# A change to a kernel

A Trainium2 kernel in raw Bass. Each change is traced through the code before it is run; then its result is given, and at the end why.

## The inputs

From the reference program:

~~~python
D_MODEL = 1024
BATCH = 1
SEQ = 1024
DEPTH = 1
MIX_WIDTH = D_MODEL // 2
HG_KEY_DIM = 128
HG_HEADS = MIX_WIDTH // HG_KEY_DIM
HG_VAL_DIM = MIX_WIDTH // HG_HEADS
HG_KEY_WIDTH = HG_HEADS * HG_KEY_DIM
HG_WIDTH = HG_HEADS * HG_VAL_DIM
HG_CHUNK = 64
DIFF_HEAD_DIM = 64
DIFF_HEADS = MIX_WIDTH // (2 * DIFF_HEAD_DIM)
DIFF_QK_WIDTH = DIFF_HEADS * 2 * DIFF_HEAD_DIM
DIFF_V_WIDTH = DIFF_HEADS * 2 * DIFF_HEAD_DIM
Q_BLOCK = 128
IN_WIDTH = 2 * HG_KEY_WIDTH + 2 * HG_WIDTH + 2 * DIFF_QK_WIDTH + 2 * DIFF_V_WIDTH + 2 * D_MODEL
RMS_EPS = 1e-6
kernel_name = "hybrid_hgrn2_diffattn_gated_block"
_drawn_inputs = setup_inputs
def setup_inputs(seed: int = 0) -> dict:
    key = jax.random.key(seed)
    ks = jax.random.split(key, 20)
    f32 = jnp.float32
    n = lambda k, shape, s: jax.random.normal(k, shape, f32) * s
    return {
        "x": n(ks[0], (BATCH, SEQ, D_MODEL), 1.0),
        "c": n(ks[1], (BATCH, D_MODEL), 1.0),
        "w_ada": n(ks[2], (DEPTH, D_MODEL, 3 * D_MODEL), D_MODEL ** -0.5),
        "b_ada": n(ks[3], (DEPTH, 3 * D_MODEL), 0.01),
        "g_pre": 1.0 + n(ks[4], (DEPTH, D_MODEL), 0.02),
        "g_post": 1.0 + n(ks[5], (DEPTH, D_MODEL), 0.02),
        "w_in": n(ks[6], (DEPTH, D_MODEL, IN_WIDTH), D_MODEL ** -0.5),
        "lb_logits": n(ks[7], (DEPTH + 1, HG_KEY_WIDTH), 0.5),
        "hg_norm_gain": 1.0 + n(ks[8], (DEPTH, HG_WIDTH), 0.02),
        "lambda_q1": n(ks[9], (DEPTH, DIFF_HEAD_DIM), 0.1),
        "lambda_k1": n(ks[10], (DEPTH, DIFF_HEAD_DIM), 0.1),
        "lambda_q2": n(ks[11], (DEPTH, DIFF_HEAD_DIM), 0.1),
        "lambda_k2": n(ks[12], (DEPTH, DIFF_HEAD_DIM), 0.1),
        "diff_norm_gain": 1.0 + n(ks[13], (DEPTH, DIFF_V_WIDTH), 0.02),
        "w_branch_a": n(ks[14], (DEPTH, HG_WIDTH, D_MODEL), HG_WIDTH ** -0.5),
        "w_branch_b": n(ks[15], (DEPTH, DIFF_V_WIDTH, D_MODEL), DIFF_V_WIDTH ** -0.5),
        "w_out": n(ks[16], (DEPTH, D_MODEL, D_MODEL), D_MODEL ** -0.5),
    }
def setup_inputs(seed=0):
    import zlib
    import numpy as np
    out = dict(_drawn_inputs(seed))
    spreads = {}
    factors = {'b_ada': 3.826,
     'g_pre': 3.243,
     'g_post': 13.595,
     'hg_norm_gain': 31.342,
     'lambda_q1': 27.691,
     'lambda_k1': 41.558,
     'lambda_k2': 37.352,
     'diff_norm_gain': 38.007,
     'lambda_q2': 8.0}
    for name, (base, spread) in spreads.items():
        noise = np.random.default_rng([zlib.crc32(name.encode()), seed]).standard_normal(out[name].shape)
        drawn = base * np.exp(spread * noise) if base else spread * noise
        out[name] = __import__('jax').numpy.asarray(drawn.astype(out[name].dtype))
    for name, factor in factors.items():
        out[name] = (out[name] * factor).astype(out[name].dtype)
    return out
~~~

## The kernel

This version passes the check below. Parts that the changes do not touch are left out, as marked.

~~~python
from contextlib import ExitStack
import numpy as np
import concourse.bass as bass
from concourse import mybir
ALU = mybir.AluOpType
ACT = mybir.ActivationFunctionType
AX_X = mybir.AxisListType.X
F32 = mybir.dt.float32
F32R = mybir.dt.float32r
I32 = mybir.dt.int32
P = 128
D = 1024
S = 1024
KT = D // P
NT = S // P
HALF = 512
HEADS = 4
# ... lines 18 to 20 left out
LAM_INIT = 0.8 - 0.6 * 1.0
# ... lines 22 to 27 left out
RS_HALF = 2.0 ** -6
# ... lines 29 to 33 left out
PROD = 7
STEPS = GROUPS * PROD
ROUND = 4 * PROD
M1, M2, M6, M5, M7, M3, M4 = range(PROD)
# ... lines 38 to 58 left out
def act_reads(n):
    return sum((m % PROD) in COPIED for m in range(n + 1))
def dve_reads(n):
    return sum((m % PROD) in ADDED for m in range(2 * PROD, n + 1))
SLOTS = 2 * STEPS
ROUND_SLOTS = 2 * ROUND
ROWS = [7, 6, 5, 4, 3, 2, 1, 0]
QK_AT = [2, 7, 12, 17, 22, 27, 32, 36]
EXP_AT = [4, 9, 14, 19, 24, 29, 34, 37]
COMB_AT = [6, 11, 16, 21, 26, 31, 35, 39]
# ... lines 69 to 76 stand in the diff
VT_AT, KT_AT, ST_AT, O_AT, SSA_AT = (21, 26), (50, 51), (53, 54), (56, 57), (61, 63)
CLIPA_AT, SQA_AT, OVERA_AT, ROOTA_AT, FINA_AT = (58, 59), (59, 60), (63, 70), (73, 73), (75, 76)
# ... lines 79 to 88 stand in the diff
        s = m - ROUND_SLOTS * (h + 1)
        for name, at in (("dvt", DVT_AT), ("ssb", SSB_AT)):
            out += [(name, h, z) for z in range(2) if s == at[z]]
        for p, i in enumerate(ROWS):
# ... lines 93 to 96 left out
            out += [("tr", h, 2 * i + half) for half, at in enumerate(TR_AT[p]) if s == at]
    for h in range(HEADS):
        s = m - ROUND_SLOTS * h
        if s in LEV_AT:
            out.append(("lev", h, LEV_AT.index(s)))
# ... lines 102 to 116 left out
    return sum(x[0] in names for x in ORDER[:AT[u]])
def y_act(u):
    return before(u, [k for k, e in BANK_Y.items() if e == "act"])
def y_dve(u):
    return before(u, [k for k, e in BANK_Y.items() if e == "dve"])
# ... lines 122 to 129 left out
def build(nc, x, c, w_ada, b_ada, g_pre, g_post, w_in, lb_logits, hg_norm_gain, lambda_q1, lambda_k1,
          lambda_q2, lambda_k2, diff_norm_gain, w_branch_a, w_branch_b, w_out, out):
    ctx = ExitStack()
    with ctx:
# ... lines 134 to 140 left out
        ADA_AT = [[8 + kk / 2 for kk in range(KT)], [12 + kk / 2 for kk in range(KT)],
                  [4 + kk for kk in range(KT)]]
        ada = [[block_at(f"ada{p}_{kk}", ADA_AT[p][kk], (b - a) / 4) for kk in range(KT)]
               for p, (a, b) in enumerate(PIECES)]
        acc = block_at("acc", 36, 2)
        sq_x = block_at("sq_x", 38)
        x_in = block_at("x_in", 20, 8)
# ... lines 148 to 158 left out
        sc = block_at("sc", 39)
# ... lines 160 to 179 left out
        Y_AT = [36, 38, 40, 41, 43, 37, 39, 42]
        y = [block_at(f"y{m}", Y_AT[m]) for m in range(KT)]
        y_lo = [block_at(f"y_lo{m}", Y_AT[m], 1, F32R) for m in range(KT)]
        sb = [block_at(f"sb{m}", 44 + m) for m in range(KT)]
        y_hi = [block_at(f"y_hi{m}", 44 + m, 1, F32R) for m in range(KT)]
# ... lines 185 to 204 left out
        ident = small("ident", P)
        causal = small("causal", P)
        ones = small("ones", P)
# ... lines 208 to 213 left out
        c_col, b_mod, b_gate = col(KT), col(2 * KT), col(KT)
        pre_col, post_col = col(KT), col(KT)
        gain_a, gain_b, lb_raw = col(HEADS), col(HEADS), col(2 * HEADS)
        VECS = used[0]
        vec_cols = cols[:, 0:VECS]
        c_sig, c_silu, gate_col = col(KT), col(KT), col(KT)
# ... lines 220 to 227 left out
        ss_o, r_o, t_o = col(NT), col(NT), col(1)
        assert used[0] <= 256
        o_dram = [nc.dram_tensor(f"o_kept{b}", [HEADS, P, S], F32).ap() for b in "ab"]
        pj = [ctx.enter_context(nc.psum_tensor(f"pj{n}", [P, HALF], F32)) for n in range(2)]
        sp = ctx.enter_context(nc.psum_tensor("sp", [P, 2, 1024], F32))
        bx = ctx.enter_context(nc.psum_tensor("bx", [P, HALF], F32))
        by = ctx.enter_context(nc.psum_tensor("by", [P, HALF], F32))
        def sem(name):
            return ctx.enter_context(nc.semaphore(name))
        s_small = sem("s_small")
        s_vect = sem("s_vect")
        s_vec = sem("s_vec")
        s_lam = sem("s_lam")
        s_xl = [sem(f"s_xl{n}") for n in range(NT)]
        s_ada = [[sem(f"s_ada{p}_{kk}") for kk in range(KT // 2)] for p in range(2)]
        s_const = sem("s_const")
        s_sigc = sem("s_sigc")
# ... lines 245 to 247 left out
        s_rx = sem("s_rx")
        s_rsq = sem("s_rsq")
        s_xna, s_xnb = sem("s_xna"), sem("s_xnb")
        s_xtr = sem("s_xtr")
        s_xt = sem("s_xt")
        s_acc = sem("s_acc")
        s_modp = sem("s_modp")
        s_mod = sem("s_mod")
        s_lb = sem("s_lb")
        s_gain = sem("s_gain")
        s_dv = sem("s_dv")
        s_b, s_bh, s_bl = sem("s_b"), sem("s_bh"), sem("s_bl")
# ... lines 260 to 266 left out
        s_wlo = sem("s_wlo")
        s_first = sem("s_first")
        s_proj = sem("s_proj")
# ... lines 270 to 299 left out
        s_bro = sem("s_bro")
        s_ysum = sem("s_ysum")
        s_wo = [sem(f"s_wo{n}") for n in range(KT)]
# ... lines 303 to 309 stand in the diff
        s_gps = sem("s_gps")
        s_gp = sem("s_gp")
        s_gb = sem("s_gb")
# ... lines 313 to 324 left out
        ctx.enter_context(nc_ok)
        block = ctx.enter_context(nc.Block())
        mod_bank = sp[:, 1, HALF:2 * HALF]
# ... lines 328 to 334 stand in the diff
        def home(g, j, half):
            name, n = tile_of(g, j)
# ... lines 337 to 348 left out
        def _(sp_):
            def load_w(g):
                for m in range(4):
# ... lines 352 to 354 left out
                    sp_.dma_start(w_raw[g % 2][m][:, :].rearrange("p (k n) -> p k n", k=4),
                                  w_in_v[:, 4 * kh:4 * kh + 4, base:base + P]).then_inc(s_wq[g % 2][m], 16)
            def load_wb(m):
                b, mm = divmod(m, KT)
                if m >= 2:
                    sp_.wait_ge(s_wblo, m - 1)
                src = (w_branch_a if b == 0 else w_branch_b)[0].rearrange("(k p) n -> p k n", p=P)
                sp_.dma_start(wb_raw[m % 2][:, :].rearrange("p (k n) -> p k n", k=HEADS),
                              src[:, :, mm * P:(mm + 1) * P]).then_inc(s_wb[m % 2], 16)
            def load_half(g, kh):
                for j in range(2):
                    name, n = tile_of(g, j)
                    base = BASE[name] + P * n
# ... lines 368 to 383 stand in the diff
                sp_.dma_start(lam_in[:, n, :], t.to_broadcast([P, 64])).then_inc(s_lam, 16)
            for g in range(2, GROUPS):
                sp_.wait_ge(s_wlo, 6 if g == 2 else use(PROD * (g - 1)))
                load_w(g)
                if g == 3:
                    sp_.wait_ge(s_bl, 16)
                    sp_.wait_ge(s_t4, 1)
                    sp_.wait_ge(s_t3, 1)
                    for kk in range(KT):
                        if kk >= 4:
                            sp_.wait_ge(s_agd, kk - 3)
                        sp_.dma_start(ada_g[kk % 4][:, :],
                                      w_ada[0, kk * P:(kk + 1) * P, 2 * D:3 * D]).then_inc(s_agl[kk % 4], 16)
                r, pair = divmod(g, 4)
                if pair == 3 and 1 <= r <= HEADS:
                    sp_.wait_ge(s_oah, 2 * r)
                    sp_.dma_start(o_dram[0][r - 1], oa[:, :]).then_inc(s_kept[0], 16)
# ... lines 401 to 441 left out
        def _(pool):
# ... lines 443 to 523 left out
            def wb_low(m):
# ... lines 525 to 528 left out
                pool.tensor_tensor(wb_lo[z][:, :], wb_raw[z][:, :], wb_hi[z][:, :].bitcast(F32),
                                   ALU.subtract).then_inc(s_wblo, 1)
            def wo_low(kk):
# ... lines 532 to 539 stand in the diff
                    wo_low(m - 6)
            pool.wait_ge(s_y2f, NT)
# ... lines 542 to 544 left out
        def _(pe):
            def unit(u):
# ... lines 547 to 555 left out
                if name == "qk":
# ... lines 557 to 562 left out
                    for c0 in range(0, w, HALF):
                        c1_ = min(c0 + HALF, w)
                        for m in range(2):
                            rows = slice(64 * m, 64 * m + 64)
                            last = pe.matmul(sp[:, m, c0:c1_], dq[rows, i * P:(i + 1) * P], dk[rows, c0:c1_],
# ... lines 568 to 571 left out
                if name == "tr":
                    i, half = divmod(n, 2)
                    pe.wait_ge(s_comb, row_no(h, i) + 1)
                    for kk in range(4 * half, min(i + 1, 4 * half + 4)):
                        last = pe.transpose(bx[:, (kk % 4) * P:(kk % 4 + 1) * P], p0[i % 2][:, kk * P:(kk + 1) * P],
                                            ident[:, :])
                elif name == "pv":
                    i = n
                    pe.wait_ge(s_xa, x_act(("tr", h, 2 * i + (i >= 4))) + 1)
                    for kk in range(i + 1):
                        last = pe.matmul(by[:, 0:P], va_tok[:, kk * P:(kk + 1) * P], at[:, kk * P:(kk + 1) * P],
                                         start=(kk == 0), stop=(kk == i))
                elif name in ("vt", "dvt"):
# ... lines 585 to 588 left out
                    for kk in range(4):
                        cc = 4 * n + kk
                        last = pe.transpose(bx[:, kk * P:(kk + 1) * P], stage[:, cc * P:(cc + 1) * P], ident[:, :])
                elif name == "lev":
# ... lines 593 to 599 left out
                    for cc in range(NT):
                        for z in range(2):
                            zs = slice(cc * P + 64 * z, cc * P + 64 * z + 64)
                            zp = slice(64 * z, 64 * z + 64)
                            if n == 0:
                                last = pe.matmul(by[zp, cc * 64:(cc + 1) * 64], k[:, zs], q[:, zs], start=True, stop=True)
                            elif n < 7:
                                qv = q[:, zs].rearrange("p (b s j) -> p b s j", s=2, j=LEVELS[n - 1])[:, :, 1, :]
                                last = pe.matmul(by[zp, cc * 32:(cc + 1) * 32], k[:, zs], qv, start=True, stop=True)
                            elif z == 0:
                                last = pe.matmul(by[zp, cc * 64:(cc + 1) * 64], k[:, zs],
                                                 q[:, cc * P + 64:(cc + 1) * P], start=True, stop=True)
                elif name == "kt":
                    pe.wait_ge(s_upd, 8 * h + 8)
                    for kk in range(4):
                        cc = 4 * n + kk
                        last = pe.transpose(by[:, kk * P:(kk + 1) * P], k[:, cc * P:(cc + 1) * P], ident[:, :])
                elif name == "st":
                    pe.wait_ge(s_ya, y_act(("kt", h, n)) + 1)
                    for cc in range(4 * n, min(4 * n + 4, NT - 1)):
                        cs = slice(cc * P, (cc + 1) * P)
                        last = pe.matmul(by[:, (cc % 4) * P:(cc % 4 + 1) * P], kt[:, cs], v_tok[:, cs], start=True, stop=True)
                elif name == "o":
                    pe.wait_ge(s_yd, y_dve(("st", h, 1)) + 1)
                    for cc in range(4 * n, 4 * n + 4):
                        cs = slice(cc * P, (cc + 1) * P)
                        dst = by[:, (cc % 4) * P:(cc % 4 + 1) * P]
                        last = pe.matmul(dst, v_tok[:, cs], sc[:, cs], start=True, stop=(cc == 0))
                        if cc > 0:
                            last = pe.matmul(dst, st[:, (cc - 1) * P:cc * P], q[:, cs], start=False, stop=True)
                elif name == "ssa":
                    pe.wait_ge(s_sqa, 2 * h + n + 1)
                    last = pe.matmul(by[:, :], ones[:, :], k[:, n * HALF:(n + 1) * HALF], start=True, stop=True)
                elif name == "ssb":
                    pe.wait_ge(s_sqb, 2 * h + n + 1)
                    last = pe.matmul(bx[:, :], ones[:, :], (sig, p1)[n][:, 0:HALF], start=True, stop=True)
                last.then_inc(s_unit[name], 1)
            pe.wait_ge(s_const, N_IDENT)
            pe.wait_ge(s_small, 7 * 16)
# ... lines 639 to 666 stand in the diff
                v = 4 * kh + j
                bank, wh, wl = first_banks[j][th], w_hi[slot(v)][:, ks], w_lo[slot(v)][:, ks]
                m = ((M1, M7), (M2, M3))[kh][th]
                first, last = kh == 0 and kk == 0, kh == 1 and kk == 3
# ... lines 671 to 681 stand in the diff
                for j in range(4):
                    if kk == 0:
                        pe.wait_ge(s_wlo, j + 1)
# ... lines 685 to 710 stand in the diff
                        unit(u)
                j, th, kk = 2 + n // 8, n // 4 % 2, n % 4
                if n % 8 == 0:
                    pe.wait_ge(s_wlo, 5 + j)
                last = first_product(j, 1, th, kk)
                if kk == 3:
                    last.then_inc(s_proj if th else s_first, 1)
            def product(n, half):
                g, m = divmod(n, PROD)
                v = use(n)
                if half == 0:
# ... lines 722 to 727 left out
                    pe.wait_ge(s_wlo, v + 1)
                    if g == 2 and m in (M6, M5, M7, M4):
                        pe.wait_ge(s_blo[m], 1)
                fresh = m in (M1, M2, M5)
                for kk in (2 * half, 2 * half + 1):
                    ks = slice(kk * P, (kk + 1) * P)
                    bank, wh, wl = pj[n % 2], w_hi[slot(v)][:, ks], w_lo[slot(v)][:, ks]
                    pe.matmul(bank[:, :], wh, part(b_hi[m], kk), start=(fresh and kk == 0), stop=False, skip_group_check=True)
                    pe.matmul(bank[:, :], wh, part(b_lo[m], kk), start=False, stop=False, skip_group_check=True)
                    last = pe.matmul(bank[:, :], wl, part(b_hi[m], kk), start=False, stop=(kk == 3), skip_group_check=True)
# ... lines 738 to 744 stand in the diff
                    last.then_inc(s_gps, 1)
                for u in units(m):
# ... lines 747 to 750 left out
            def branch(n):
# ... lines 752 to 765 left out
                for h in range(HEADS):
# ... lines 767 to 771 left out
                    last = pe.matmul(bank[:, :], wb_lo[z][:, hs], o_hi[b][:, os_], start=False, stop=(h == HEADS - 1))
                last.then_inc(s_unit["br"], 1)
            for n in range(4 * KT):
                branch(n)
                if n == 16:
                    pe.wait_ge(s_pja, act_reads(STEPS - 1))
                    pe.wait_ge(s_pjd, dve_reads(STEPS - 1))
                    for e in range(KT):
                        last = pe.matmul(pj[e // 4][:, (e % 4) * P:(e % 4 + 1) * P], gate_col[:, e:e + 1].to_broadcast([P, P]),
                                         ident[:, :], start=True, stop=True)
                    last.then_inc(s_gb, 1)
            for t in range(NT - 1):
                if t >= 2:
# ... lines 785 to 791 stand in the diff
                        for n in range(2):
                            last = pe.matmul(sp[:, t % 2, n * HALF:(n + 1) * HALF], lhs, part(rhs[kk], n),
                                             start=(kk == 0 and lhs is yh and rhs is wo_hi),
                                             stop=(kk == KT - 1 and lhs is yl))
                last.then_inc(s_y2, 1)
            for n in range(2):
                pe.wait_ge(s_y2f, NT - 2)
                for kk in range(KT):
                    yh, yl = (b[kk][:, (NT - 1) * P:NT * P] for b in (y_hi, y_lo))
                    for lhs, rhs in ((yh, wo_hi), (yh, wo_lo), (yl, wo_hi)):
                        last = pe.matmul(sp[:, 1, n * HALF:(n + 1) * HALF], lhs, part(rhs[kk], n),
                                         start=(kk == 0 and lhs is yh and rhs is wo_hi),
                                         stop=(kk == KT - 1 and lhs is yl))
                last.then_inc(s_y2, 1)
        @block.scalar
        def _(act):
# ... lines 808 to 812 left out
            def square(t):
                act.wait_ge(s_xl[t], 16)
                if t:
                    act.wait_ge(s_ssx, t)
                act.activation(sq_x[:, :], x_in[:, t * D:(t + 1) * D], ACT.Square,
                               accum_out=ss_x[:, t:t + 1]).then_inc(s_ssx, 1)
            def root(half):
                act.wait_ge(s_rx, half + 1)
                r = r_x[:, 4 * half:4 * half + 4]
                act.activation(r, r, ACT.Sqrt, scale=RS_HALF * RS_HALF).then_inc(s_rsq, 1)
            def scale_x(t):
                x_t = x_in[:, t * D:(t + 1) * D]
                act.activation(x_t, x_t, ACT.Copy, scale=r_x[:, t:t + 1]).then_inc(s_xnb, 1)
            def x_out(n):
                half, kk = divmod(n, KT)
                act.wait_ge(s_xtr, n + 1)
                act.activation(part(xq[kk // 4][half], kk % 4), xt_bank[n], ACT.Copy).then_inc(s_xt, 1)
            HI_OF = ((M1, M7), (M2, M3))
            def affine(e):
                kh, th, kk = e // 8, e // 4 % 2, e % 4
                t = part(xq[kh][th], kk)
                act.wait_ge(s_xt, KT * th + 4 * kh + kk + 1)
                act.activation(t, t, ACT.Identity, scale=mod_s[:, 4 * kh + kk:4 * kh + kk + 1],
                               bias=mod_b[:, 4 * kh + kk:4 * kh + kk + 1]).then_inc(s_b, 1)
            def block_high(e):
                kh, th, kk = e // 8, e // 4 % 2, e % 4
                act.wait_ge(s_b, e + 1)
                act.activation(part(b_hi[HI_OF[kh][th]], kk), part(xq[kh][th], kk), ACT.Copy).then_inc(s_bh, 1)
            def blocks(e0, e1):
                affine(e0)
                for e in range(e0 + 1, e1):
# ... lines 844 to 884 stand in the diff
                if th:
                    act.wait_ge(s_proj, 5 + j)
                else:
                    act.wait_ge(s_first, j + 1)
                act.activation(part((f, q, stage, gate_a)[j], th), first_banks[j][th], ACT.Copy).then_inc(s_pja, 1)
            def sum_high(m, raw):
                act.activation(b_hi[m][:, :], raw[:, :], ACT.Copy).then_inc(s_bhi[m], 1)
            def event(n):
# ... lines 893 to 896 left out
                act.wait_ge(s_proj, use(n) + 1)
# ... lines 898 to 1034 left out
            def wb_high(m):
                z = m % 2
                act.wait_ge(s_wb[z], 16 * (m // 2 + 1))
                if m >= 2:
                    act.wait_ge(s_unit["br"], 2 * (m - 1))
                act.activation(wb_hi[z][:, :], wb_raw[z][:, :], ACT.Copy).then_inc(s_wbhi, 1)
# ... lines 1041 to 1044 left out
            for m in range(2 * PROD, SLOTS + 2):
# ... lines 1046 to 1097 left out
                if m in SUM_HIGH_AT:
                    e = SUM_HIGH_AT[m]
                    if e == M6:
                        act.wait_ge(s_t2, 4)
                    elif e == M5:
                        act.wait_ge(s_t1, 4)
                    elif e == M7:
# ... lines 1105 to 1109 left out
                    act.wait_ge(s_lamd, 1)
                    act.activation(lam_exp, lam_sum, ACT.Exp).then_inc(s_lame, 1)
                if m == 2 * (STEPS - PROD + M2 + 3):
# ... lines 1113 to 1120 stand in the diff
                    act.wait_ge(s_unit["br"], 16)
                act.activation(wo_hi[kk][:, :], wo_raw[kk][:, :], ACT.Copy).then_inc(s_wohi, 1)
            for n in range(4 * KT):
                if n % 2 == 0 and 2 <= n < 4 * KT - 2:
                    wb_high(n // 2 + 1)
# ... lines 1126 to 1131 left out
                if n == 18:
                    act.wait_ge(s_gb, 1)
                    act.activation(gp_row[:, 0:HALF], pj[0][:, :], ACT.Copy)
                    act.activation(gp_row[:, HALF:D], pj[1][:, :], ACT.Copy).then_inc(s_gpr, 1)
# ... lines 1136 to 1148 left out
            for n in range(2):
                act.wait_ge(s_y2, NT + n)
                act.wait_ge(s_y2s, NT - 1 + n)
                act.activation(sq_o[:, 0:HALF], sp[:, 1, n * HALF:(n + 1) * HALF], ACT.Square,
                               accum_out=(ss_o[:, NT - 1:NT], t_o)[n]).then_inc(s_y2s, 1)
            root_o(NT - 1)
        @block.vector
        def _(dve):
            seq = [0]
            def then(ins):
                seq[0] += 1
                ins.then_inc(s_dv, 1)
                dve.wait_ge(s_dv, seq[0])
            dve.wait_ge(s_vect, 1)
# ... lines 1163 to 1172 stand in the diff
                then(dve.tensor_scalar(ss_x[:, ts], ss_x[:, ts], RS / D, EPS * RS, ALU.mult, ALU.add))
                dve.reciprocal(r_x[:, ts], ss_x[:, ts]).then_inc(s_rx, 1)
            def scale_x(t):
                x_t = x_in[:, t * D:(t + 1) * D]
                dve.tensor_scalar(x_t, x_t, r_x[:, t:t + 1], None, ALU.mult).then_inc(s_xna, 1)
            def add_ada(p, kk):
                a, b = PIECES[p]
# ... lines 1180 to 1189 stand in the diff
                a, b = PIECES[p]
                dve.wait_ge(s_modp, p + 1)
                psum = mod_bank[:, 0:2 * KT].rearrange("p (z e) -> p z e", z=2)
                then(dve.tensor_tensor(mod_both[:, :, a:b], psum[:, :, a:b], b_both[:, :, a:b], ALU.add))
                dve.scalar_tensor_tensor(out=mod_s[:, a:b], in0=mod_1[:, a:b], scalar=1.0, in1=pre_col[:, a:b], op0=ALU.add,
                                         op1=ALU.mult).then_inc(s_mod, 1)
            LO_OF = ((M1, M7), (M2, M3))
            def block_low(e):
                kh, th, kk = e // 8, e // 4 % 2, e % 4
                m = LO_OF[kh][th]
                dve.wait_ge(s_bh, e + 1)
                dve.tensor_tensor(part(b_lo[m], kk), part(xq[kh][th], kk), part(b_hi[m], kk).bitcast(F32),
# ... lines 1202 to 1240 stand in the diff
            dve.wait_ge(s_t1, 4)
            for kk in range(4):
                block_low(12 + kk)
            for kk in range(4):
                dve.tensor_tensor(part(b_raw[M6], kk), part(xq[1][1], kk), part(b_raw[M5], kk), ALU.subtract).then_inc(s_t2, 1)
            dve.wait_ge(s_t2, 4)
            dve.tensor_tensor(b_raw[M4][:, :], xq[1][0][:, :], b_raw[M6][:, :], ALU.subtract).then_inc(s_t4, 1)
            dve.wait_ge(s_proj, 4)
            dve.tensor_tensor(b_raw[M7][:, :], xq[1][1][:, :], xq[0][1][:, :], ALU.subtract).then_inc(s_t3, 1)
            def sum_low(m, raw):
                dve.wait_ge(s_bhi[m], 1)
                dve.tensor_tensor(b_lo[m][:, :], raw[:, :], b_hi[m][:, :].bitcast(F32), ALU.subtract).then_inc(s_blo[m], 1)
            dve.wait_ge(s_gain, 1)
            dve.wait_ge(s_sigc, 3)
            dve.wait_ge(s_const, N_CONST)
# ... lines 1256 to 1306 left out
            def unit(u):
# ... lines 1308 to 1316 left out
                elif name == "lev":
                    dve.wait_ge(s_unit["lev"], 8 * h + n + 1)
                    if n == 0:
                        if h:
                            dve.wait_ge(s_unit["o"], 2 * h)
                        for z in range(2):
# ... lines 1323 to 1326 left out
                            ins = dve.tensor_tensor(dst, src, eye.to_broadcast([64, NT, 64]), ALU.mult)
# ... lines 1328 to 1349 left out
                elif name == "st":
# ... lines 1351 to 1355 left out
                    for cc in range(4 * n, min(4 * n + 4, NT - 1)):
# ... lines 1357 to 1359 left out
                        else:
                            ins = dve.scalar_tensor_tensor(out=dst, in0=st[:, (cc - 1) * P:cc * P], scalar=f128_[:, cc:cc + 1],
# ... lines 1362 to 1397 left out
            for m in range(2 * PROD, SLOTS + 2):
# ... lines 1399 to 1411 left out
                if m < SLOTS:
# ... lines 1413 to 1419 left out
                for h, e in recurrence(m, FINA_AT):
                    dve.wait_ge(s_rta, 2 * h + e + 1)
                    finish(part(oa, e), part(rms, e), gain_a[:, h:h + 1], part(gate_a, e), s_oah)
                for h, e in attention(m, CLIPB_AT):
                    clip_b(h, e)
# ... lines 1425 to 1432 stand in the diff
                    else:
                        dve.wait_ge(s_agd, kk)
                        dve.scalar_tensor_tensor(out=acc_g[:, :], in0=ada_g[kk % 4][:, :], scalar=c_silu[:, kk:kk + 1],
                                                 in1=acc_g[:, :], op0=ALU.mult, op1=ALU.add).then_inc(s_agd, 1)
                if m in SUM_LOW_AT:
                    sum_low(SUM_LOW_AT[m], b_raw[SUM_LOW_AT[m]])
                if m == 47:
                    dve.wait_ge(s_lam, 64)
                    then(dve.tensor_tensor(lam_in[:, 0, :], lam_in[:, 0, :], lam_in[:, 1, :], ALU.mult))
                    then(dve.tensor_tensor(lam_in[:, 2, :], lam_in[:, 2, :], lam_in[:, 3, :], ALU.mult))
                    dve.reduce_sum(lam_sum[:, 0:1], lam_in[:, 0, :], AX_X)
                    dve.reduce_sum(lam_sum[:, 1:2], lam_in[:, 2, :], AX_X).then_inc(s_lamd, 1)
                if m == 61:
# ... lines 1446 to 1452 stand in the diff
                if m == 2 * (STEPS - PROD + M6 + 3):
                    o_low(0)
            o_low(1)
            def y_low(m):
                dve.wait_ge(s_yhi, m + 1)
                dve.tensor_tensor(y_lo[m][:, :], y[m][:, :], y_hi[m][:, :].bitcast(F32),
                                  ALU.subtract).then_inc(s_ylo, 1)
            for n in range(4 * KT):
# ... lines 1461 to 1469 left out
                if b == 0:
                    dve.tensor_tensor(part(y[m], half), bank[:, :], part(y[m], half), ALU.mult).then_inc(s_bro, 1)
                else:
# ... lines 1473 to 1479 stand in the diff
                if t == NT - 1:
                    dve.wait_ge(s_y2s, NT + 1)
                    then(dve.tensor_tensor(ss_o[:, t:t + 1], ss_o[:, t:t + 1], t_o, ALU.add))
                else:
                    dve.wait_ge(s_y2s, t + 1)
                then(dve.tensor_scalar(ss_o[:, t:t + 1], ss_o[:, t:t + 1], RS / D, EPS * RS, ALU.mult, ALU.add))
                dve.reciprocal(r_o[:, t:t + 1], ss_o[:, t:t + 1]).then_inc(s_ro, 1)
                dve.wait_ge(s_rsqo, t + 1)
            for t in range(NT - 1):
# ... lines 1489 to 1493 left out
                dve.scalar_tensor_tensor(out=y2n[t % 2][:, :], in0=sp[:, t % 2, :], scalar=r_o[:, t:t + 1], in1=gp_row[:, :],
                                         op0=ALU.mult, op1=ALU.mult).then_inc(s_y2f, 1)
# ... lines 1496 to 1522 left out
~~~

## The check

Each version is built for the chip and then run in the instruction-level simulator with its race detector on. The run must end, and the outputs must be finite and agree with the reference within bounds. A version can fail by a data race, a semaphore race, a deadlock, NaN or inf, wrong values, a read of memory that it has not written, or a refusal by the build. The simulator fills memory that was never written with NaN and refuses most reads of bytes that still belong to an earlier tile.

## Change 1, to the kernel above

~~~diff
--- before.py
+++ after.py
@@ -69,8 +69,8 @@
 TR_AT = [(8, 9), (13, 14), (18, 19), (23, 24), (28,), (33,), (37,), (41,)]
 PV_AT = [11, 16, 21, 26, 30, 35, 39, 43]
 DVT_AT = (0, 3)
-SSB_AT = (34, 48)
-CLIPB_AT, SQB_AT, OVERB_AT, ROOTB_AT, FINB_AT = (30, 45), (31, 46), (42, 50), (45, 53), (46, 54)
+SSB_AT = (34, 50)
+CLIPB_AT, SQB_AT, OVERB_AT, ROOTB_AT, FINB_AT = (30, 45), (31, 46), (42, 51), (45, 53), (46, 54)
 GATEB_AT, MULB_AT = (10, 13), (11, 14)
 F_AT = (10, 13)
 LEV_AT = [18, 23, 28, 32, 37, 41, 45, 48]
@@ -79,10 +79,12 @@
 GATEA_AT, MULA_AT = (25, 28), (26, 29)
 GATEA_0, MULA_0 = (30, 33), (31, 34)
 SUM_HIGH_AT = {16: M6, 20: M5, 24: M7, 28: M4}
-SUM_LOW_AT = {17: M6, 21: M5, 32: M7, 36: M4}
-ADA_G_AT = [30, 34, 36, 39, 42, 45, 50, 52]
+SUM_LOW_AT = {17: M6, 21: M5, 26: M7, 30: M4}
 EVICT_AT = {19: (2, 0), 23: (2, 1), 27: (3, 0), 29: (3, 1)}
+Y_LOW_POOL = [0, 2, 4]
 PIECES = [(0, 2), (2, 4), (4, 8)]
+DIRECT = [[4, 5, 6, 7], [0, 1, 2, 3]]
+ADDS = [4, 8, 16]
 def units(m):
     out = []
     for h in range(HEADS):
@@ -303,7 +305,7 @@
         s_wohi = sem("s_wohi")
         s_wolo = sem("s_wolo")
         s_yhi = sem("s_yhi")
-        s_ylo = sem("s_ylo")
+        s_ylo, s_ylop = sem("s_ylo"), sem("s_ylop")
         s_agl = [sem(f"s_agl{n}") for n in range(4)]
         s_agd = sem("s_agd")
         s_gpr = sem("s_gpr")
@@ -328,7 +330,7 @@
         br_banks = [by, bx, sp[:, 1, 0:HALF], sp[:, 1, HALF:2 * HALF]]
         first_banks = [[by[:, :], bx[:, :]], [pj[0][:, :], pj[1][:, :]],
                        [sp[:, 0, 0:HALF], sp[:, 0, HALF:2 * HALF]], [sp[:, 1, 0:HALF], mod_bank]]
-        XT_BANKS = [0, 1, 2, 3, 4, 5, 6, 0, 4, 5, 6, 4, 5, 6, 4, 5]
+        XT_BANKS = [0, 1, 2, 3, 4, 5, 6, 0, 6, 4, 5, 6, 6, 6, 6, 6]
         xt_bank = [[first_banks[j][th] for th in range(2) for j in range(4)][n] for n in XT_BANKS]
         def part(t, n):
             return t[:, n * HALF:(n + 1) * HALF]
@@ -368,16 +370,22 @@
                     sp_.dma_start(w_raw[g][2 * j + kh][:, :].rearrange("p (k n) -> p k n", k=4),
                                   w_in_v[:, 4 * kh:4 * kh + 4, base:base + P]).then_inc(s_wq[g][2 * j + kh], 16)
             w_mod = w_ada[0, :, 0:2 * D].rearrange("k (z f) -> k z f", z=2)
-            for half in range(2):
+            def load_x(half):
                 for t in range(4 * half, 4 * half + 4):
                     sp_.dma_start(x_in[:, t * D:(t + 1) * D], x_v[t * P:(t + 1) * P, :]).then_inc(s_xl[t], 16)
-                load_half(half, 0)
-            for p, (a, b) in enumerate(PIECES):
+            def load_piece(p):
+                a, b = PIECES[p]
                 for kk in range(KT):
-                    if p == 2 and kk == 0:
-                        sp_.wait_ge(s_acc, KT)
                     sp_.dma_start(ada[p][kk][:, :].rearrange("p (z f) -> p z f", z=2),
                                   w_mod[kk * P:(kk + 1) * P, :, a * P:b * P]).then_inc(s_ada[p % 2][kk // 2], 16)
+            load_x(0)
+            load_half(0, 0)
+            load_piece(0)
+            load_half(1, 0)
+            load_piece(1)
+            load_x(1)
+            sp_.wait_ge(s_modp, 1)
+            load_piece(2)
             for half in range(2):
                 load_half(half, 1)
             for n, t in enumerate((lambda_q1, lambda_k1, lambda_q2, lambda_k2)):
@@ -532,8 +540,13 @@
                 pool.wait_ge(s_wohi, kk + 1)
                 pool.tensor_tensor(wo_lo[kk][:, :], wo_raw[kk][:, :], wo_hi[kk][:, :].bitcast(F32),
                                    ALU.subtract).then_inc(s_wolo, 1)
+            def y_low(m):
+                pool.wait_ge(s_yhi, m + 1)
+                pool.tensor_tensor(y_lo[m][:, :], y[m][:, :], y_hi[m][:, :].bitcast(F32), ALU.subtract).then_inc(s_ylop, 1)
             for m in range(2 * KT):
                 wb_low(m)
+                if m - 10 in Y_LOW_POOL:
+                    y_low(m - 10)
                 if 3 <= m < 7:
                     wo_low(m - 3)
                 if 10 <= m < 14:
@@ -639,28 +652,38 @@
             pe.transpose(mod_bank[:, 0:VECS], vec_rows[0:VECS, :], ident[0:VECS, 0:VECS]).then_inc(s_vect, 1)
             def x_block(n):
                 half, kk = divmod(n, KT)
-                if n == 0:
-                    pe.wait_ge(s_xna, 4)
-                elif n == KT:
-                    pe.wait_ge(s_xnb, 4)
+                if n == KT:
+                    pe.wait_ge(s_xna, 6)
+                    pe.wait_ge(s_xnb, 2)
                 if n == 7:
                     pe.wait_ge(s_xt, 1)
-                elif n >= 8:
-                    pe.wait_ge(s_xt, n - 3 if n < 11 else n - 2)
+                elif n == 11:
+                    pe.wait_ge(s_xt, 9)
+                elif n >= 12:
+                    pe.wait_ge(s_xt, n)
                 for t in range(4):
                     last = pe.transpose(xt_bank[n][:, t * P:(t + 1) * P],
                                         x_in[:, (4 * half + t) * D + kk * P:(4 * half + t) * D + (kk + 1) * P], ident[:, :])
                 last.then_inc(s_xtr, 1)
+            def mod_direct(p, kk):
+                a, b = PIECES[p]
+                pe.wait_ge(s_ada[p][kk // 2], 32)
+                for z in range(2):
+                    for e in range(a, b):
+                        c0 = z * P * (b - a) + P * (e - a)
+                        last = pe.matmul(mod_bank[:, KT * z + e:KT * z + e + 1], ada[p][kk][:, c0:c0 + P], c_silu[:, kk:kk + 1],
+                                         start=(p == 0 and kk == DIRECT[p][0] and z == 0 and e == a), stop=False, skip_group_check=True)
+                return last
             def mod_columns(p):
                 a, b = PIECES[p]
-                pe.wait_ge(s_acc, KT * (p + 1))
-                if p:
+                pe.wait_ge(s_acc, ADDS[p])
+                if p == 2:
                     pe.wait_ge(s_mod, p)
                 for z in range(2):
                     for e in range(a, b):
                         c0 = 2 * P * a + z * P * (b - a) + P * (e - a)
                         last = pe.matmul(mod_bank[:, KT * z + e:KT * z + e + 1], acc[:, c0:c0 + P], ones[:, 0:1],
-                                         start=True, stop=True)
+                                         start=(p == 2), stop=True, skip_group_check=True)
                 last.then_inc(s_modp, 1)
             def first_product(j, kh, th, kk):
                 ks = slice(kk * P, (kk + 1) * P)
@@ -671,11 +694,27 @@
                 pe.matmul(bank, wh, part(b_hi[m], kk), start=first, stop=False, skip_group_check=True)
                 pe.matmul(bank, wh, part(b_lo[m], kk), start=False, stop=False, skip_group_check=True)
                 return pe.matmul(bank, wl, part(b_hi[m], kk), start=False, stop=last, skip_group_check=True)
-            for n in range(KT):
-                x_block(n)
+            for _ in range(2):
+                pe.matmul(first_banks[3][0], ident[:, :], sc[:, 0:HALF], start=True, stop=True)
+            for t in range(4):
+                if t == 3:
+                    pe.wait_ge(s_xnb, 1)
+                else:
+                    pe.wait_ge(s_xna, t + 1)
+                for n in range(KT - 1):
+                    last = pe.transpose(xt_bank[n][:, t * P:(t + 1) * P], x_in[:, t * D + n * P:t * D + (n + 1) * P], ident[:, :])
+                    if t == 3:
+                        last.then_inc(s_xtr, 1)
+                if t == 1:
+                    pe.wait_ge(s_gain, 1)
+                if t >= 1:
+                    mod_direct(0, DIRECT[0][t - 1])
+            mod_direct(0, DIRECT[0][3])
+            mod_columns(0)
+            x_block(KT - 1)
             pe.wait_ge(s_const, N_CONST)
-            pe.wait_ge(s_vec, 1)
-            mod_columns(0)
+            for kk in DIRECT[1]:
+                mod_direct(1, kk)
             pe.wait_ge(s_xt, KT)
             for kk in range(4):
                 pe.wait_ge(s_bl, kk + 1)
@@ -685,26 +724,34 @@
                     first_product(j, 0, 0, kk)
                 if kk == 0:
                     mod_columns(1)
-                elif kk < 3:
-                    for n in range(4):
-                        x_block(KT + 4 * (kk - 1) + n)
-            mod_columns(2)
+            for n in range(4):
+                x_block(KT + n)
+            pe.wait_ge(s_xt, KT + 3)
+            for kk in range(4):
+                pe.wait_ge(s_bl, 4 + kk + 1)
+                for j in range(2):
+                    last = first_product(j, 0, 1, kk)
+                    if kk == 3:
+                        last.then_inc(s_proj, 1)
+                x_block(KT + 4 + kk)
+                if kk == 1:
+                    mod_columns(2)
             pe.wait_ge(s_xt, 2 * KT)
-            for j in range(4):
+            for j in range(2, 4):
                 if j == 3:
                     pe.wait_ge(s_mod, len(PIECES))
                 for kk in range(4):
-                    if j == 0:
-                        pe.wait_ge(s_bl, 4 + kk + 1)
                     last = first_product(j, 0, 1, kk)
                 last.then_inc(s_proj, 1)
-            for j, th in ((0, 0), (1, 0), (0, 1), (1, 1)):
-                pe.wait_ge(s_wlo, 5 + j)
+            for th in range(2):
                 for kk in range(4):
-                    if j == 0:
-                        pe.wait_ge(s_bl, 8 + 4 * th + kk + 1)
-                    last = first_product(j, 1, th, kk)
-                last.then_inc(s_proj if th else s_first, 1)
+                    pe.wait_ge(s_bl, 8 + 4 * th + kk + 1)
+                    for j in range(2):
+                        if kk == 0 and th == 0:
+                            pe.wait_ge(s_wlo, 5 + j)
+                        last = first_product(j, 1, th, kk)
+                        if kk == 3:
+                            last.then_inc(s_proj if th else s_first, 1)
             for n in range(16):
                 if n < PROD * 2:
                     for u in units(2 * PROD + n):
@@ -738,7 +785,7 @@
                 if half == 1:
                     last.then_inc(s_proj, 1)
             for m in range(4 * PROD, SLOTS):
-                if m == 54:
+                if m == 53:
                     pe.wait_ge(s_agd, KT)
                     for e in range(KT):
                         last = pe.matmul(bx[:, e:e + 1], acc_g[:, e * P:(e + 1) * P], ones[:, 0:1], start=True, stop=True)
@@ -785,7 +832,10 @@
                     pe.wait_ge(s_y2f, t - 1)
                 for kk in range(KT):
                     if t == 0:
-                        pe.wait_ge(s_ylo, kk + 1)
+                        if kk in Y_LOW_POOL:
+                            pe.wait_ge(s_ylop, Y_LOW_POOL.index(kk) + 1)
+                        else:
+                            pe.wait_ge(s_ylo, kk + 1 - sum(e < kk for e in Y_LOW_POOL))
                         pe.wait_ge(s_wolo, kk + 1)
                     yh, yl = (b[kk][:, t * P:(t + 1) * P] for b in (y_hi, y_lo))
                     for lhs, rhs in ((yh, wo_hi), (yh, wo_lo), (yl, wo_hi)):
@@ -844,41 +894,44 @@
                     affine(e)
                     block_high(e - 1)
                 block_high(e1 - 1)
-            square(0)
-            square(1)
+            act.wait_ge(s_const, 3)
+            act.activation(t_o, ones[:, 0:1], ACT.Sqrt)
+            for t in range(4):
+                square(t)
+            root(0)
             act.wait_ge(s_vec, 1)
             act.activation(c_sig, c_col, ACT.Sigmoid).then_inc(s_sigc, 1)
             act.wait_ge(s_lb, 1)
             act.activation(lb, lb_diff, ACT.Sigmoid).then_inc(s_sigc, 1)
             act.activation(one_less_lb, lb_diff, ACT.Sigmoid, scale=-1.0).then_inc(s_sigc, 1)
-            square(2)
-            square(3)
-            root(0)
-            for t in range(4, NT):
+            scale_x(3)
+            act.activation(t_o, ones[:, 0:1], ACT.Sqrt)
+            for n in range(KT):
+                x_out(n)
+            act.wait_ge(s_mod, 1)
+            blocks(0, 1)
+            blocks(1, 2)
+            square(4)
+            square(5)
+            act.wait_ge(s_mod, 2)
+            blocks(2, 4)
+            for t in range(6, NT):
                 square(t)
             root(1)
             act.wait_ge(s_rsq, 2)
-            for n in range(4):
+            scale_x(7)
+            x_out(KT)
+            blocks(4, 5)
+            for n in range(KT + 1, KT + 3):
                 x_out(n)
-            scale_x(4)
-            x_out(4)
-            x_out(5)
-            scale_x(5)
-            x_out(6)
-            x_out(7)
-            act.wait_ge(s_mod, 1)
-            blocks(0, 1)
-            blocks(1, 2)
-            scale_x(6)
-            scale_x(7)
-            act.wait_ge(s_mod, 2)
-            blocks(2, 4)
-            for n in range(KT, KT + 4):
-                x_out(n)
-            blocks(4, 5)
-            for n in range(KT + 4, 2 * KT):
-                x_out(n)
-            blocks(5, 8)
+            blocks(5, 6)
+            x_out(KT + 3)
+            x_out(KT + 4)
+            blocks(6, 7)
+            x_out(KT + 5)
+            blocks(7, 8)
+            x_out(KT + 6)
+            x_out(KT + 7)
             act.wait_ge(s_mod, 3)
             blocks(8, 16)
             def first_out(j, th):
@@ -1113,8 +1166,8 @@
                     o_high(0)
                 if m == 2 * (STEPS - PROD + M7 + 2):
                     o_high(1)
-                if m in (SLOTS - 4, SLOTS - 2):
-                    wb_high((m - SLOTS + 4) // 2)
+                if m in (SLOTS - 10, SLOTS - 8):
+                    wb_high((m - SLOTS + 10) // 2)
             def wo_high(kk):
                 act.wait_ge(s_wo[kk], 16)
                 if kk == 4:
@@ -1163,10 +1216,6 @@
             dve.tensor_copy(vec_cols, mod_bank[:, 0:VECS]).then_inc(s_vec, 1)
             dve.wait_ge(s_vec, 1)
             dve.tensor_tensor(lb_diff, lb_raw[:, 0:HEADS], lb_raw[:, HEADS:2 * HEADS], ALU.subtract).then_inc(s_lb, 1)
-            dve.wait_ge(s_sigc, 1)
-            then(dve.tensor_tensor(c_silu, c_col, c_sig, ALU.mult))
-            dve.tensor_scalar(gain_a, gain_a, RS_HALF, None, ALU.mult)
-            dve.tensor_scalar(gain_b, gain_b, (1.0 - LAM_INIT) * RS_HALF, None, ALU.mult).then_inc(s_gain, 1)
             def norm(half):
                 dve.wait_ge(s_ssx, 4 * half + 4)
                 ts = slice(4 * half, 4 * half + 4)
@@ -1180,10 +1229,10 @@
                 part_acc = acc[:, 2 * P * a:2 * P * b]
                 if kk % 2 == 0:
                     dve.wait_ge(s_ada[p % 2][kk // 2], 64 if p == 2 else 32)
-                if kk == 0:
-                    dve.tensor_scalar(part_acc, ada[p][kk][:, :], c_silu[:, 0:1], None, ALU.mult).then_inc(s_acc, 1)
+                if kk == (0, KT // 2, 0)[p]:
+                    dve.tensor_scalar(part_acc, ada[p][kk][:, :], c_silu[:, kk:kk + 1], None, ALU.mult).then_inc(s_acc, 1)
                 else:
-                    dve.wait_ge(s_acc, KT * p + kk)
+                    dve.wait_ge(s_acc, ADDS[p] - (KT // 2, KT, KT)[p] + kk)
                     dve.scalar_tensor_tensor(out=part_acc, in0=ada[p][kk][:, :], scalar=c_silu[:, kk:kk + 1], in1=part_acc,
                                              op0=ALU.mult, op1=ALU.add).then_inc(s_acc, 1)
             def mod_piece(p):
@@ -1202,39 +1251,42 @@
                                   ALU.subtract).then_inc(s_bl, 1)
             norm(0)
             dve.wait_ge(s_rsq, 1)
-            for t in range(4):
-                scale_x(t)
+            scale_x(0)
+            scale_x(1)
+            dve.wait_ge(s_sigc, 1)
+            then(dve.tensor_tensor(c_silu, c_col, c_sig, ALU.mult))
+            dve.tensor_scalar(gain_a, gain_a, RS_HALF, None, ALU.mult)
+            dve.tensor_scalar(gain_b, gain_b, (1.0 - LAM_INIT) * RS_HALF, None, ALU.mult).then_inc(s_gain, 1)
+            scale_x(2)
             for kk in range(4):
                 add_ada(0, kk)
-            norm(1)
-            for kk in range(4, KT):
-                add_ada(0, kk)
-            add_ada(1, 0)
-            add_ada(1, 1)
             mod_piece(0)
-            add_ada(1, 2)
-            add_ada(1, 3)
+            add_ada(1, 4)
             block_low(0)
-            add_ada(1, 4)
             add_ada(1, 5)
             block_low(1)
             add_ada(1, 6)
             add_ada(1, 7)
+            mod_piece(1)
+            block_low(2)
+            block_low(3)
             add_ada(2, 0)
-            mod_piece(1)
             add_ada(2, 1)
-            block_low(2)
-            add_ada(2, 2)
-            block_low(3)
-            add_ada(2, 3)
+            norm(1)
+            dve.wait_ge(s_rsq, 2)
+            for t in range(4, 7):
+                scale_x(t)
+            for kk in range(2, 4):
+                add_ada(2, kk)
+            block_low(4)
             add_ada(2, 4)
             add_ada(2, 5)
-            block_low(4)
+            block_low(5)
             add_ada(2, 6)
             add_ada(2, 7)
+            block_low(6)
+            block_low(7)
             mod_piece(2)
-            for e in range(5, 8):
-                block_low(e)
             for kk in range(4):
                 dve.tensor_tensor(part(b_raw[M5], kk), part(xq[0][1], kk), part(xq[0][0], kk), ALU.subtract).then_inc(s_t1, 1)
                 block_low(8 + kk)
@@ -1425,8 +1477,8 @@
                 for h, e in attention(m, OVERB_AT):
                     dve.wait_ge(s_xa, x_act(("ssb", h, e)) + 1)
                     over(sig[:, :], s_rvb)
-                if m in ADA_G_AT:
-                    kk = ADA_G_AT.index(m)
+                if m in range(30, 54, 3):
+                    kk = (m - 30) // 3
                     dve.wait_ge(s_agl[kk % 4], 16 * (kk // 4 + 1))
                     if kk == 0:
                         dve.tensor_scalar(acc_g[:, :], ada_g[0][:, :], c_silu[:, 0:1], None, ALU.mult).then_inc(s_agd, 1)
@@ -1446,7 +1498,7 @@
                     dve.wait_ge(s_lame, 1)
                     then(dve.tensor_tensor(neg_lam, lam_exp[:, 1:2], lam_exp[:, 0:1], ALU.subtract))
                     then(dve.tensor_scalar(neg_lam, neg_lam, -LAM_INIT, None, ALU.add))
-                if m == 55:
+                if m == 54:
                     dve.wait_ge(s_gps, 1)
                     then(dve.tensor_tensor(gate_col, bx[:, 0:KT], b_gate, ALU.add))
                     dve.tensor_tensor(gate_col, gate_col, post_col, ALU.mult).then_inc(s_gp, 1)
@@ -1473,7 +1525,7 @@
                     dve.tensor_tensor(part(sb[m], half), bank[:, :], part(sb[m], half), ALU.mult).then_inc(s_bro, 1)
                     dve.wait_ge(s_bro, n + 1)
                     dve.tensor_tensor(part(y[m], half), part(y[m], half), part(sb[m], half), ALU.add).then_inc(s_ysum, 1)
-                    if half == 0 and m:
+                    if half == 0 and m and m - 1 not in Y_LOW_POOL:
                         y_low(m - 1)
             y_low(KT - 1)
             def norm_o(t):
~~~

### Trace

1. Hunks in order.
- Schedule tables: `SSB_AT`, `OVERB_AT`, `SUM_LOW_AT` move; `ADA_G_AT` goes; `Y_LOW_POOL`, `DIRECT`, `ADDS` come.
- Semaphores: `s_ylop` added.
- `XT_BANKS`: the second x half mostly uses index 6.
- SP: `load_x`, `load_piece`; `s_modp` 1 replaces `s_acc` 8 before piece 2.
- Pool: `y_low` for m = 0, 2, 4.
- PE `x_block`: new `s_xna`/`s_xnb`/`s_xt` waits; `mod_direct` added; `mod_columns` accumulates for p = 0, 1.
- PE prologue: two matmuls read `sc`; transposes go tile by tile; `first_product` is regrouped.
- PE tail: gate columns at m = 53, `s_ylo` split in two.
- ACT prologue: two dummy `Sqrt` into `t_o`; squares, roots, scales and copies reordered.
- ACT tail: `wb_high` at SLOTS-10 and SLOTS-8.
- DVE: `c_silu` and gains moved, `add_ada` halved for pieces 0 and 1, scales now 0,1,2,4,5,6; `acc_g` every third slot; gate at 54; `y_low` skips the pool's three.

2. SP reuse. `ada[2][4..7]` start at blocks 8..11 and `ada[0]` spans 8 to 12. Can piece 2 land on unread piece 0? `s_modp` 1 is incremented by the last matmul of `mod_columns(0)`, after `mod_direct(0, 4..7)` and after `pe.wait_ge(s_acc, 4)`. Matmuls complete in order, so both sets of readers are finished. `s_ada[0][*]` stands at 32 until then and grows to 64 afterwards, so no wait for 32 is met by the wrong piece.

3. Accumulator counts. Piece 0: kk 0..3 take `s_acc` to 4; the wait value is 4-4+kk. Piece 1: kk 4..7, wait 8-8+kk = 5, 6, 7 after its first add, total 8. Piece 2: wait 16-8+kk = 9..15, total 16. These match `ADDS`.

4. x banks. Indices 4, 5, 6 are bx, pj1, sp[0] upper half. Block 7 reuses index 0 after `s_xt` 1. Blocks 8, 9, 10 come after `s_xt` 8. Block 11 waits for 9, that is block 8 copied out. Blocks 12..15 wait for 12..15, so the previous copy is complete each time. Products for th = 1 in bx and pj1 wait for `s_xt` 11, which covers blocks 9 and 10; j = 2 waits for 16. No overwrite is found.

5. Scales. DVE does 0, 1, 2, 4, 5, 6, giving `s_xna` 6; ACT does 3 and 7, giving `s_xnb` 2. `x_block(8)` waits for exactly 6 and 2. In the first half PE waits 1, 2, 3 on `s_xna` and 1 on `s_xnb`. The counts agree.

6. Which order protects the reader of `r_x` in ACT's `scale_x(3)`? The old code had `act.wait_ge(s_rsq, 2)` ahead of every ACT scale. The new list is `root(0)`; `act.wait_ge(s_vec, 1)`; Sigmoid to `c_sig`; `act.wait_ge(s_lb, 1)`; two Sigmoids; `scale_x(3)`. `root(0)` writes `r_x[:, 0:4]` and increments `s_rsq`. `scale_x(3)` reads `scale=r_x[:, 3:4]` and its body has no wait. `s_rsq` is not waited on by ACT until `act.wait_ge(s_rsq, 2)`, long after.

7. Could another wait close it? `s_vec` 1 and `s_lb` 1 are incremented by DVE before `norm(0)`, so before `s_rx` 1 and hence before this root. They say nothing about its completion. The `s_sigc` increments are not waited on by ACT. DVE's own `dve.wait_ge(s_rsq, 1)` orders DVE only, and no semaphore incremented after that is waited on by ACT before the scale. The Trainium skill's VectorE page says that same-engine read-after-write needs a semaphore, with a ScalarE accumulator output used as the next `scale` measured stale. It also measured that one intervening DVE op removed the staleness; here three Sigmoids intervene, so silicon may give good values. That is timing, not an order the race detector can rely on. The kernel itself waits in like places: `act.wait_ge(s_b, e + 1)` before ACT reads ACT's block, and `act.wait_ge(s_ssx, t)` between squares. This pair is left unordered.

8. Are the dummy `t_o` writes similarly loose? The first is followed by `square(1)`, which waits for `s_ssx` 1 from a later ACT instruction; with in-order completion that covers the first write. `s_const` 3 for `ones` sits among omitted constant writes and is not judged.

9. `c_silu` for `mod_direct`: PE waits for `s_gain` 1 at t = 1, before the first direct matmul; `then` completes `c_silu` earlier. Flags: only the first direct matmul has start, clearing the bank's bits; columns 2, 3, 10, 11 then overwrite and accumulate. The values are right.

10. Bank sharing in `mod_bank`. `mod_piece(0)` on DVE reads columns 0, 1, 8, 9 after `s_modp` 1. PE goes on through `x_block(7)` (`s_xt` 1), `s_const`, and `mod_direct(1, 0)` (`s_ada[1][0]` 32). Does any of these follow the DVE read? `s_xt` 1 comes from `x_out(0)`, ahead of ACT's `s_mod` 1 wait, and the DMA has no link to it. The columns differ but the bank and quadrants are the same. The removed p = 1 wait on `s_mod` is covered for `mod_columns(1)` by `s_acc` 8, but not for `mod_direct(1)`. The PSUM page asks for guarding by bank × quadrant, so this is a second unordered pair.

11. The warm-up reads `sc[:, 0:HALF]`. Its first writer and the value of `N_IDENT` are in omitted lines; nothing is concluded.

12. Later counts. kh = 1: `s_first` 1, 2 and `s_proj` 5, 6 for j = 0, 1, matching `act.wait_ge(s_proj, 5 + j)`. `s_ylo` indices: kk = 1 waits 1, kk = 3 waits 2, kk = 5 waits 3, kk = 6 waits 4, kk = 7 waits 5; DVE makes m = 1, 3, 5, 6, 7. Pool makes 0, 2, 4 in SBUF, legal operands. `range(30, 54, 3)` gives eight slots ending at 51, before 53.

13. Deadlock. DVE at `mod_piece(0)` needs PE, which needs `s_xnb` 1 and `s_gain`, both issued earlier without needing piece 0. ACT's `s_mod` 1 wait follows all eight first-half copies. No cycle is seen.

14. Weighing. The earliest fault is the ACT read of `r_x[:, 3:4]` after `root(0)` without any wait, present on every schedule. The `mod_bank` sharing comes after it and is of the same kind. The forecast is a data race reported in the prologue.

Verdict before the run: it fails with a data race (chance of passing: 9 in 100).

### Result

The version failed with a data race.

~~~text
RaceCondition: Single-core race (core 0)
READ(cols_234) without proper synchronization with prior op WRITE(cols_234) which is Activation instruction #13, but this READ is only synchronized with Activation instructions through #12.
Prior Instruction I-6707 : ACT Activation wait:S[s_rx]>=1 out=[dt.float32@cols_234_set+132:[[256, 128], [1, 4]]] in=[dt.float32@cols_234_set+132:[[256, 128], [1, 4]], 0, 0.000244140625, 0] func=ActivationFunctionType.Sqrt  update:S[s_rsq]++1
Current Instruction I-6713 : ACT Activation out=[dt.float32@x_in_96_set+3072:[[8192, 128], [1, 1024]]] in=[dt.float32@x_in_96_set+3072:[[8192, 128], [1, 1024]], 0, dt.float32@cols_234_set+135:[[256, 128], [1, 1]], 0] func=ActivationFunctionType.Copy  update:S[s_xnb]++1
~~~

## Trying a fix

Steps 6 and 7 found it: instruction #13, I-6707, is `root(0)`, and I-6713 is `scale_x(3)`, reading column 135 of the 132 to 135 just written, synchronized only through #12. A wait on `s_rsq` must precede it. Step 10's missing PE wait on `s_mod` is mended too.

~~~diff
--- before.py
+++ after.py
@@ -714,4 +714,5 @@
             x_block(KT - 1)
             pe.wait_ge(s_const, N_CONST)
+            pe.wait_ge(s_mod, 1)
             for kk in DIRECT[1]:
                 mod_direct(1, kk)
@@ -905,4 +906,5 @@
             act.activation(lb, lb_diff, ACT.Sigmoid).then_inc(s_sigc, 1)
             act.activation(one_less_lb, lb_diff, ACT.Sigmoid, scale=-1.0).then_inc(s_sigc, 1)
+            act.wait_ge(s_rsq, 1)
             scale_x(3)
             act.activation(t_o, ones[:, 0:1], ACT.Sqrt)
~~~

`s_rsq` reaches 1 only when `root(0)` completes, so the scale then reads ordered data; `root(1)` increments after that wait. The PE wait needs `mod_piece(0)`, whose `s_modp` 1 PE has already issued, and whose adds need only loads and `c_silu`, so no cycle arises. Both waits add order and change no count or space. The remaining risk is a hidden fault in the late schedule, such as the moved gate columns in `bx` or the earlier `wb_high`, whose neighbours are partly left out. Chance of passing: 80 in 100.

The patched version passed the check.

The run confirms that the two waits together pass the check; the patched version was not run on a chip. `act.wait_ge(s_rsq, 1)` cures the reported pair. `pe.wait_ge(s_mod, 1)` answers the bank sharing of step 10, but no run tested it alone, so it is not proven that the check needed it. It gives up the overlap of piece 1's direct matmuls with `mod_piece(0)`.

## Why change 1 failed

Issue order on ACT is not synchronization: a read of what an earlier ACT activation wrote needs a wait or an explicit drain that orders it after that write's completion, for instance a wait on the write itself or on a later ACT activation, as in step 8. The rule comes from the message and agrees with the Trainium skill's VectorE page. In the starting kernel every ACT scale came after `act.wait_ge(s_rsq, 2)`, and DVE scaled tile 3 behind its own `s_rsq` wait. With three Sigmoids between, harm on a chip is unclear; not run.

The trace in hindsight. The forecasts of the trace and of the fix were right. Steps 6 and 7 decided the first by listing each ACT wait between `root(0)` and `scale_x(3)`.

Step 10's pair, `mod_direct(1)` writing `mod_bank` beside DVE's read in `mod_piece(0)`, is not reported by the failing run, which stopped at the first pair. The patched version orders it, so whether the checker would have reported it is not known.

Step 11 rested on left-out lines; the patched version keeps that warm-up read of `sc` and the dummy `t_o` writes of step 8, so the simulator accepts both.

To carry over. When work moves to another engine or ahead of a wait, list the waits that engine itself still makes between the producer's increment and the new read, even where both instructions sit on the same queue. When one PSUM bank serves several pieces, also check the next piece's writes against the previous piece's reader.
